# A change to a kernel

A Trainium2 kernel in raw Bass. Each change is traced through the code before it is run; then its result is given, and at the end why.

## The inputs

From the reference program:

~~~python
D_MODEL = 1024
BATCH = 1
SEQ = 512
DEPTH = 1
HGRN_HEADS = 4
HGRN_DK = 128
HGRN_DV = 128
HGRN_WIDTH = HGRN_HEADS * HGRN_DV
HGRN_CHUNK = 64
ATT_HEADS = 8
ATT_DH = 64
ATT_WIDTH = ATT_HEADS * ATT_DH
IDX_HEADS = 8
IDX_DIM = 64
TOPK_MAX = 256
Q_BLOCK = 128
N_BUCKETS = 32
MAX_DISTANCE = 128
MIX_WIDTH = HGRN_WIDTH + ATT_WIDTH
FFN_HIDDEN = -(-8 * D_MODEL // (3 * 256)) * 256
EPS = 1e-6
PROJ_SIZES = (HGRN_HEADS * HGRN_DK,
              HGRN_HEADS * HGRN_DK,
              HGRN_WIDTH,
              HGRN_WIDTH,
              ATT_WIDTH,
              ATT_WIDTH,
              ATT_WIDTH,
              IDX_HEADS * IDX_DIM,
              IDX_DIM,
              IDX_HEADS)
PROJ_TOTAL = sum(PROJ_SIZES)
PROJ_SPLITS = tuple(int(v) for v in np.cumsum(PROJ_SIZES)[:-1])
kernel_name = "hymba_hgrn2_dsa_sandwich_block"
_drawn_inputs = setup_inputs
def setup_inputs(seed: int = 0) -> dict:
    key = jax.random.key(seed)
    ks = jax.random.split(key, 14)
    f32 = jnp.float32
    n = lambda k, shape, s: jax.random.normal(k, shape, f32) * s
    return {
        "x": n(ks[0], (BATCH, SEQ, D_MODEL), 1.0),
        "w_in": n(ks[1], (DEPTH, D_MODEL, PROJ_TOTAL), D_MODEL ** -0.5),
        "lb_logits": n(ks[2], (DEPTH + 1, HGRN_HEADS * HGRN_DK), 0.5),
        "hgrn_gnorm": 1.0 + n(ks[3], (DEPTH, HGRN_DV), 0.1),
        "rel_bias": n(ks[4], (N_BUCKETS, ATT_HEADS), 0.5),
        "w_o": n(ks[5], (DEPTH, MIX_WIDTH, D_MODEL), MIX_WIDTH ** -0.5),
        "norm_pre_mix": 1.0 + n(ks[6], (DEPTH, D_MODEL), 0.1),
        "norm_post_mix": 1.0 + n(ks[7], (DEPTH, D_MODEL), 0.1),
        "norm_pre_ffn": 1.0 + n(ks[8], (DEPTH, D_MODEL), 0.1),
        "norm_post_ffn": 1.0 + n(ks[9], (DEPTH, D_MODEL), 0.1),
        "w_gate": n(ks[10], (DEPTH, D_MODEL, FFN_HIDDEN), D_MODEL ** -0.5),
        "w_up": n(ks[11], (DEPTH, D_MODEL, FFN_HIDDEN), D_MODEL ** -0.5),
        "w_down": n(ks[12], (DEPTH, FFN_HIDDEN, D_MODEL), FFN_HIDDEN ** -0.5),
    }
def setup_inputs(seed=0):
    import zlib
    import numpy as np
    out = dict(_drawn_inputs(seed))
    spreads = {}
    factors = {}
    for name, (base, spread) in spreads.items():
        noise = np.random.default_rng([zlib.crc32(name.encode()), seed]).standard_normal(out[name].shape)
        drawn = base * np.exp(spread * noise) if base else spread * noise
        out[name] = __import__('jax').numpy.asarray(drawn.astype(out[name].dtype))
    for name, factor in factors.items():
        out[name] = (out[name] * factor).astype(out[name].dtype)
    return out
~~~

## The kernel

This version passes the check below. Parts that the changes do not touch are left out, as marked.

~~~python
from contextlib import ExitStack
import numpy as np
import concourse.bass as bass
from concourse import mybir
P = 128
F32 = mybir.dt.float32
F32R = mybir.dt.float32r
U32 = mybir.dt.uint32
ALU = mybir.AluOpType
ACT = mybir.ActivationFunctionType
HEADS_A, DK = 4, 128
HEADS_B, DH = 8, 64
TOPK_MAX = 256
N_BUCKETS, MAX_DISTANCE = 32, 128
EPS = 1e-6
# ... lines 16 to 25 left out
def hymba_layer(nc, x, w_in, lb_logits, hgrn_gnorm, rel_bias, w_o, norm_pre_mix, norm_post_mix,
                norm_pre_ffn, norm_post_ffn, w_gate, w_up, w_down, onehot, out):
    _, S, D = x.shape
    F = w_gate.shape[2]
    TB = S // P
    KT = D // P
    FT = F // P
    W = HEADS_A * DK
    TOP = min(TOPK_MAX, S // 4)
    assert (S, D, W, TB, KT, FT, TOP) == (512, 1024, 512, 4, 8, 22, 128)
# ... lines 36 to 42 left out
    x2_d = nc.dram_tensor("x2_aside", [P, TB * D], F32, kind="Internal").ap()
# ... lines 44 to 50 left out
    for c in range(FT // 2):
        chunks += [("gate", c), ("up", c)]
    J_DN = len(chunks)
    chunks += [("down", c) for c in range(FT // 2)]
# ... lines 55 to 61 left out
    for g, (j, kind, c, m) in enumerate(groups):
# ... lines 63 to 72 left out
    TURN_LAG, PV_LAG = 3, 5
    unit_order = [(0, h) for h in range(HEADS_B - 2)] + [(1, h) for h in range(5)] + [(0, HEADS_B - 2), (0, HEADS_B - 1)]
    unit_order += [(1, h) for h in range(5, HEADS_B)] + [(b, h) for b in range(2, TB) for h in range(HEADS_B)]
    LAST_KEYS = unit_order.index((0, HEADS_B - 2))
    BESIDE = {len(groups) - 2: (4, range(4)), len(groups) - 1: (3, range(4, 9))}
    COPY_FIRST = (LAST_KEYS - 2, LAST_KEYS)
    SB = [j for j in range(J_FF + 4, J_DN)]
    NS = len(SB)
    S_HI = CH + 3 * 512
# ... lines 82 to 88 stand in the diff
    MID = NB
    with ExitStack() as ctx:
        def sb(name, shape, dt=F32):
            return ctx.enter_context(nc.sbuf_tensor(name, shape, dt))
        def sem(name):
            return ctx.enter_context(nc.semaphore(name))
        PS = ctx.enter_context(nc.psum_tensor("PS", [P, 8, 512], F32))
        with ExitStack() as low:
            hT_f = low.enter_context(nc.sbuf_tensor("hT_f", [P, 2 * KT * S], F32))
        hT_hi = sb("hT_hi", [P, KT, S], F32R)
        hT_lo = sb("hT_lo", [P, KT, S], F32R)
        with ExitStack() as low:
            W_f = low.enter_context(nc.sbuf_tensor("W_f", [P, 6, CH], F32))
# ... lines 102 to 106 left out
        N1, N2 = FT * 2 * S, 7936
# ... lines 108 to 110 left out
        with ExitStack() as low:
            low.enter_context(nc.sbuf_tensor("A1_front", [P, 6144], F32))
            QK = low.enter_context(nc.sbuf_tensor("QK", [P, 3, HEADS_B, S], F32R))
        with ExitStack() as low:
            low.enter_context(nc.sbuf_tensor("A1_most", [P, 18432], F32))
            w_x = low.enter_context(nc.sbuf_tensor("w_x", [P, 2, CH], F32R))
        ff_lo = sb("ff_lo", [P, FT, S], F32R)
# ... lines 118 to 129 left out
        ss = sb("ss", [P, 40])
        ms = sb("ms", [P, 40])
# ... lines 132 to 177 left out
        mixed, shared = A2[:, 5120:5632], A2[:, 5632:5888]
        fraw = [a1(f * S, S) for f in range(FT)]
        xsum = a1(4096, 2048).rearrange("p (k t) -> p k t", k=KT)
        SC = {1: A2[:, 6144:6400], 2: A2[:, 6400:6784], 3: A2[:, 6784:7296]}
        gain_out = A2[:, 6144:7168]
        raw_ikw = A2[:, 7296:7296 + KT * IKW]
        Bh = A2[:, 0:4096].rearrange("p (h c) -> p h c", h=HEADS_B)
        T_HI = {1: s_t[:, 0, :], 2: s_t[:, 1, :], 3: w_lo[:, 1, 0:1024], 4: A2_r[:, 5888:6912]}
        T_LO = {1: s_t[:, 2, :], 2: s_t[:, 3, :], 3: w_lo[:, 1, 1024:2048], 4: A2_r[:, 6912:7936]}
# ... lines 187 to 193 stand in the diff
        s_x = [sem(f"x_landed{t}") for t in range(TB)]
        s_gin = sem("gain_in_landed")
        s_ones = sem("row_of_ones")
        s_gps0 = sem("gain_in_psum")
        s_small = sem("small_landed")
        s_raw = [sem(f"raw_landed{i}") for i in range(2)]
        s_ikw = sem("ikw_raw_landed")
        s_raw_half = sem("first_w_half_landed")
        s_hi_half = sem("first_w_hi_half")
# ... lines 203 to 209 left out
        s_sqh = sem("square_of_last_half")
        s_ss = sem("sumsq_ready")
        s_rs = sem("rstd_ready")
        s_pool = sem("pool_chain")
        s_dve = sem("dve_chain")
# ... lines 215 to 280 left out
        s_fr = sem("ff_raw_ready")
# ... lines 282 to 302 left out
        s_dsum = sem("down_sums_ready")
        s_dhi = sem("down_hi_ready")
        s_dlo = sem("down_lo_ready")
        s_step = sem("down_step_done")
        s_acc = sem("first_sweep_products")
        s_u = sem("first_sweep_copied")
        s_join = sem("first_sweep_joined")
        s_go = sem("gain_out_landed")
        s_dn = sem("down_psum")
        s_fin = sem("final_ready")
# ... lines 313 to 325 left out
            n = (g - first_group["f"]) * KT - 6
            return range(min(max(n, 0), DOTS), min(max(n + KT, 0), DOTS))
        def level_bank(l, p):
            return 4 + 2 * (l % 2) + p
        def last_of_chunk(g):
            return g + 1 == len(groups) or groups[g + 1][0] != groups[g][0]
        def evacuated(eng, g):
            eng.wait_ge(s_ev[g % 4], g // 4 + 1)
        NORMS = [("in", t) for t in range(TB)] + [("hgrn", 0)]
        for t in range(TB):
            NORMS += [("mix", t), ("ffn", t)]
        NORMS += [("out", t) for t in range(TB)]
        def norm(kind, t):
            return NORMS.index((kind, t)) + 1
        def turned_to_sbuf(eng, u, copy):
            n = (unit_order[u][0] + 1) * P
            eng.wait_ge(s_ptp, u + 1)
            if u >= 2:
                eng.wait_ge(s_pv, u - 1)
            copy(PT[u % 2][:, 0:n], PS[:, 2 + u % 2, 0:n]).then_inc(s_pts[u % 2], 1)
        def used(eng, j):
            if j < J_WO:
                eng.wait_ge(s_proj, sum(g[0] <= j for g in groups))
# ... lines 349 to 412 left out
        def kept(c):
            if c < 4:
                rows = hT_f[:, 4096 * (c // 2) + 1024 * (c % 2):4096 * (c // 2) + 1024 * (c % 2 + 1)]
                return rows.rearrange("p (k n) -> p k n", k=2)[:, :, S // 2:S]
            return a1(11264 + S_HI + 512 * (c - 4), 512).rearrange("p (k n) -> p k n", k=2)
        def pieces(t):
            return t.rearrange("p (k n) -> p k n", n=256)
        def down_landed(eng, d):
            eng.wait_ge(s_dw[d % 4], sum(32 if STEPS[e][0] == "one" else 16 for e in range(d % 4, d + 1, 4)))
        def steps_done(eng, n):
            if n == NB:
                eng.wait_ge(s_acc, 4)
            else:
                eng.wait_ge(s_step, n - (n > NB))
        def sums_before(d):
            return sum(STEPS[e][0] != "all" for e in range(d + 1))
        def block_raw(n):
            return ring3(n).rearrange("p (k c) -> p k c", k=KT)
        def block_lo(n):
            return ring3_lo(n).rearrange("p (k c) -> p k c", k=KT)
        def block_hi(n):
            return s_w[:, n % 2 * S_HI:n % 2 * S_HI + CH].rearrange("p (k c) -> p k c", k=KT)
        def sums_raw(n):
            return W_f[:, SUMS[n % 2], 0:1536].rearrange("p (i k c) -> p i k c", i=3, k=4)
        def sums_lo_of(n):
# ... lines 438 to 469 left out
        def _(sp):
            for t in range(TB):
                if t == 2:
                    sp.dma_start(raw_view(0)[:, 0:4, :], raw_src(0)[:, 0:4, :]).then_inc(s_raw_half, 16)
                sp.dma_start(xin[:, t, :], x_d[t * P:(t + 1) * P, :]).then_inc(s_x[t], 16)
            sp.dma_start(raw_view(0)[:, 4:8, :], raw_src(0)[:, 4:8, :]).then_inc(s_raw[0], 16)
            sp.dma_start(lbt[:, :, :], lb_logits.rearrange("r (h p) -> p r h", p=P)).then_inc(s_small, 16)
            sp.dma_start(gn[:, :], hgrn_gnorm.rearrange("a p -> p a")).then_inc(s_small, 16)
            sp.dma_start(tab, rel_bias).then_inc(s_small, 16)
            sp.dma_start(oh_sb, onehot).then_inc(s_small, 16)
            sp.dma_start(far[:, :], rel_bias[N_BUCKETS - 1, :].partition_broadcast(P)).then_inc(s_far, 16)
            for j in range(1, J_FF + 4):
                if j == J_IKW:
                    sp.dma_start(raw_view(j), raw_src(j)).then_inc(s_ikw, 16)
                    continue
                if ring_of(j) >= 2:
                    sp.wait_ge(s_lo, j - 2 if j - 2 <= J_IKW else j - 1)
                sp.dma_start(raw_view(j), raw_src(j)).then_inc(s_raw[ring_of(j) % 2], 16)
            for n, j in enumerate(range(J_FF + 4, J_DN)):
                if n < 2:
                    sp.wait_ge(s_lo, j - 1)
                elif n == 2:
                    sp.wait_ge(s_gu, 8)
                else:
                    sp.wait_ge(s_gu2, 2 * (n - 2))
                sp.dma_start(view(ring3(n), j), raw_src(j)).then_inc(s_raw3[n % 3], 16)
            for d, (kind, c) in enumerate(STEPS):
                if d == 0:
                    sp.wait_ge(s_gu2, 2 * (NS - 2))
                elif d < 3:
                    sp.wait_ge(s_prod, 3 * (NS - 2 + d))
                elif d == 3:
                    sp.wait_ge(s_gu2, 2 * NS)
                else:
                    steps_done(sp, d - 3)
                x, y = [wd[(2 * c + k) * P:(2 * c + k + 1) * P, :] for k in range(2)]
                if kind == "one":
                    sp.dma_start(step_raw(d)[:, 0:D], x).then_inc(s_dw[d % 4], 16)
                    sp.dma_start(step_raw(d)[:, D:D + 512], y[:, 512:D]).then_inc(s_dw[d % 4], 16)
                elif kind == "two":
                    sp.dma_start(step_raw(d)[:, 0:D], y).then_inc(s_dw[d % 4], 16)
                else:
                    sp.dma_start(view(step_raw(d), J_DN + c), raw_src(J_DN + c)).then_inc(s_dw[d % 4], 16)
            for t in range(TB):
                for half in range(2):
                    c = slice(half * 512, (half + 1) * 512)
                    sp.wait_ge(s_fin, 2 * t + half + 1)
                    sp.dma_start(out_d[t * P:(t + 1) * P, c], x2[:, t, c]).then_inc(s_out, 16)
            sp.wait_ge(s_out, 16 * 2 * TB)
        @block.gpsimd
        def _(pool):
            n_chain = [0]
            def link(ins):
                n_chain[0] += 1
                ins.then_inc(s_pool, 1)
                pool.wait_ge(s_pool, n_chain[0])
            def inv_of(col):
                pool.tensor_tensor(rstd[:, col:col + 1], ms[:, col:col + 1], mhalf[:, 0:1], ALU.pow).then_inc(s_rs, 1)
            def inv_root(col, n, width):
                link(pool.tensor_scalar(ms[:, col:col + n], ss[:, col:col + n], 1.0 / width, EPS, ALU.mult, ALU.add))
                pool.tensor_tensor(rstd[:, col:col + n], ms[:, col:col + n], mhalf[:, 0:n], ALU.pow).then_inc(s_rs, 1)
            link(pool.memset(ident[:, :], 0.0))
            pool.affine_select(out=ident[:, :], in_=ident[:, :], compare_op=ALU.not_equal, fill=1.0, base=0,
                               pattern=[[-1, P]], channel_multiplier=1).then_inc(s_const, 1)
            link(pool.memset(mhalf[:, :], -0.5))
            for t in range(2):
                pool.wait_ge(s_ss, norm("in", t))
# ... lines 537 to 540 left out
            for t in range(2, TB):
                pool.wait_ge(s_ss, norm("in", t))
                inv_of(t)
            link(pool.memset(lmask[:, :, :, :], 1.0))
            for l, z in enumerate(LEVELS):
                for e, (first, step) in enumerate(((0, 1), (P - 1, -1))):
                    v = lmask[:, l, e, :].rearrange("p (n z) -> p n z", z=z)
                    link(pool.affine_select(out=v, in_=v, compare_op=ALU.is_ge, fill=0.0, base=first,
                                            pattern=[[-2 * z, 64 // z], [0, z]], channel_multiplier=step))
                    link(pool.affine_select(out=v, in_=v, compare_op=ALU.is_ge, fill=0.0, base=z - 1 - first,
                                            pattern=[[2 * z, 64 // z], [0, z]], channel_multiplier=-step))
            link(pool.memset(mirror[:, :], 0.0))
            link(pool.affine_select(out=mirror[:, :], in_=mirror[:, :], compare_op=ALU.not_equal, fill=1.0, base=1 - P,
                                    pattern=[[1, P]], channel_multiplier=1))
            link(pool.memset(M0[:, :], 0.0))
# ... lines 556 to 567 left out
            for i, z in enumerate(LEVELS):
                halves = DECAY[z].rearrange("p (n u) -> p n u", u=2)
                pool.tensor_tensor(DECAY[2 * z].unsqueeze(2), halves[:, :, 0:1], halves[:, :, 1:2], ALU.mult).then_inc(s_T, 1)
# ... lines 571 to 585 left out
            for a, gain in enumerate((norm_post_mix, norm_pre_ffn)):
                pool.dma_start(gain_mid[:, a, :], gain[0, :].partition_broadcast(P)).then_inc(s_mid, 16)
            pool.wait_ge(s_ss, norm("hgrn", 0))
            inv_root(16, 16, DK)
            pool.wait_ge(s_rs, norm("hgrn", 0))
# ... lines 591 to 610 left out
            for k in range(TB):
                pool.wait_ge(s_ss, norm("mix", k))
                inv_of(4 + k)
                pool.wait_ge(s_ss, norm("ffn", k))
                inv_of(8 + k)
            pool.wait_ge(s_x2, TB)
            pool.dma_start(x2_d, A2[:, 0:TB * D]).then_inc(s_x2s, 16)
            pool.wait_ge(s_gu2, 2 * NS)
            pool.dma_start(gain_out, norm_post_ffn[0, :].partition_broadcast(P)).then_inc(s_go, 16)
            pool.wait_ge(s_x2s, 16)
            steps_done(pool, NB)
            pool.dma_start(A2[:, 0:TB * D], x2_d).then_inc(s_x2r, 16)
            for t in range(TB):
                pool.wait_ge(s_ss, norm("out", t))
                inv_of(12 + t)
        @block.scalar
        def _(act):
            def split(j):
                raw_landed(act, j)
                slot_free(act, j)
                act.activation(w_split(j)[0], raw_view(j), ACT.Copy).then_inc(s_hi, 1)
            def turn_hi(n, banks, t):
                act.wait_ge(s_hps, n + 1)
                act.activation(hT_hi[:, :, t * P:(t + 1) * P],
                               PS[:, banks:banks + 2, :].rearrange("p a (k t) -> p (a k) t", t=P),
                               ACT.Copy).then_inc(s_hhi, 1)
            act.dma_start(gain_row, norm_pre_mix).then_inc(s_gin, 16)
            def square_in(t):
# ... lines 639 to 641 left out
                act.activation(ya[:, 0:D], xin[:, t, :], ACT.Square, accum_out=ss[:, t:t + 1]).then_inc(s_sq, 1)
                act.wait_ge(s_sq, t + 1)
                act.activation(ms[:, t:t + 1], ss[:, t:t + 1], ACT.Copy, scale=1.0 / D, bias=EPS).then_inc(s_ss, 1)
# ... lines 645 to 664 left out
            def evac(g, heads=(0, 1)):
# ... lines 666 to 670 left out
                if kind in ("iq", "aq"):
                    if kind == "aq":
                        act.wait_ge(s_o, TB)
                    for e in range(2):
                        scale = -DH ** -0.5 if kind == "aq" else 1.0
                        act.activation(QS[0:DH, 2 * h + e, :], ps[e * DH:(e + 1) * DH, :], ACT.Copy, scale=scale)
                        act.activation(QX[DH:P, 2 * h + e, :], ps[e * DH:(e + 1) * DH, :], ACT.Copy,
                                       scale=scale).then_inc(s_sth, 1)
# ... lines 679 to 722 left out
            def attend(i):
                if i in COPY_FIRST:
                    turned_to_sbuf(act, i - TURN_LAG, lambda o, p: act.activation(o, p, ACT.Copy))
                if i < UNITS:
# ... lines 727 to 729 left out
                    act.activation(Pb[i % 4][:, 0:n], Pb[i % 4][:, 0:n], ACT.Exp, bias=nm[:, i:i + 1], scale=-1.0,
                                   accum_out=sm[:, b * HEADS_B + h:b * HEADS_B + h + 1]).then_inc(s_ex, 1)
# ... lines 732 to 738 left out
            for g, (j, kind, c, m) in enumerate(groups):
# ... lines 740 to 771 left out
                if g in (G_YNORM + 1, G_YNORM + 2):
                    act.wait_ge(s_rs, norm("hgrn", 0))
                    for i in range(8 * (g - G_YNORM - 1), 8 * (g - G_YNORM)):
                        o = act.activation(ya[:, i * DK:(i + 1) * DK], ya[:, i * DK:(i + 1) * DK], ACT.Copy,
                                           scale=rstd[:, 16 + i:17 + i])
                    o.then_inc(s_yn, 1)
                if g == G_YNORM:
                    act.wait_ge(s_ya, TB)
                    for i in range(16):
# ... lines 781 to 783 left out
                        o = act.activation(junk[:, i % 8 * DK:(i % 8 + 1) * DK], ya[:, i * DK:(i + 1) * DK],
                                           ACT.Square, accum_out=ss[:, 16 + i:17 + i])
                    o.then_inc(s_ss, 1)
# ... lines 787 to 794 left out
            def mean_square(out, src, col):
                if n_squares[0]:
                    act.wait_ge(s_sqm, n_squares[0])
                act.activation(out, src, ACT.Square, accum_out=ss[:, col:col + 1]).then_inc(s_sqm, 1)
                n_squares[0] += 1
                act.wait_ge(s_sqm, n_squares[0])
                act.activation(ms[:, col:col + 1], ss[:, col:col + 1], ACT.Copy, scale=1.0 / D, bias=EPS).then_inc(s_ss, 1)
            def square_mix(k):
                act.wait_ge(s_wo, k + 1)
                mean_square(junk_mid, PS[:, 2 * k:2 * k + 2, :].rearrange("p a n -> p (a n)"), 4 + k)
            def square_x2(k):
                act.wait_ge(s_x2, k + 1)
                mean_square(junk_mid, x2[:, k, :], 8 + k)
# ... lines 808 to 820 left out
            def gate_sigmoid(f, bank):
                act.wait_ge(s_gu, 2 * (f // 2) * 2 + (f % 2) + 1)
                if f >= 2:
                    act.wait_ge(s_fr, f - 1)
# ... lines 825 to 834 left out
            def pass_on(n, step):
                y, z, f = S_BANKS[n % 2]
                to, of, scale = ((PS[:, f, 256:512], PS[:, y, 0:256], -1.0), (PS[:, f, 0:256], PS[:, f, 256:512], 1.0),
                                 (PS[:, z, 0:256], PS[:, f, 256:512], -1.0))[step]
                act.wait_ge(s_prod, 3 * n + step + 1)
                act.activation(to, of, ACT.Copy, scale=scale).then_inc(s_seed, 1)
            def columns_of_step_hi(d):
# ... lines 842 to 844 left out
                else:
                    act.wait_ge(s_dsum, sums_before(d))
# ... lines 847 to 854 left out
                else:
                    steps_done(act, d - 2)
                n = 1536 if kind == "two" else CH
                act.activation(step_hi(d)[:, 0:n], step_raw(d)[:, 0:n], ACT.Copy).then_inc(s_dhi, 1)
            def rows_of_step_hi(d):
# ... lines 860 to 864 left out
                elif d >= 3:
                    steps_done(act, d - 2)
# ... lines 867 to 870 left out
                elif kind == "two":
                    act.wait_ge(s_dsum, sums_before(d))
                    act.activation(rows_hi(d)[:, 0:768], a1(2 * c * S + 256, 768), ACT.Copy).then_inc(s_fhi, 1)
                else:
                    act.wait_ge(s_fr, 2 * c + 2)
# ... lines 876 to 890 left out
            for n in range(NS):
# ... lines 892 to 899 left out
                if n == 1:
                    act.wait_ge(s_fr, 4)
# ... lines 902 to 906 left out
                if n % 2:
                    act.wait_ge(s_cut, n)
                    act.wait_ge(s_gu2, 2 * n)
                    if n > 1:
                        act.wait_ge(s_fr, n + 3)
# ... lines 912 to 914 left out
                if n + 1 < NS:
                    if n:
                        act.wait_ge(s_gu2, 2 * n)
                    last_hi(n + 1)
                act.wait_ge(s_p7, n + 1)
                if n:
                    act.wait_ge(s_cut, n)
                act.activation(shared, PS[:, S_BANKS[n % 2][0], 256:512], ACT.Copy).then_inc(s_p7s, 1)
            columns_of_step_hi(1)
            pass_on(NS - 1, 2)
            rows_of_step_hi(1)
            for d in range(2, ND):
                if d <= MID:
                    rows_of_step_hi(d)
                    columns_of_step_hi(d)
                else:
                    columns_of_step_hi(d)
                    rows_of_step_hi(d)
                if d == MID + 1:
                    act.wait_ge(s_acc, 1)
                    for t in range(2):
                        act.activation(first_sum[:, 512 * t:512 * (t + 1)], PS[:, 2 * t, :], ACT.Copy).then_inc(s_u, 1)
# ... lines 937 to 956 stand in the diff
            def link(ins):
                n_chain[0] += 1
                ins.then_inc(s_dve, 1)
                dve.wait_ge(s_dve, n_chain[0])
            def split(j):
                dve.wait_ge(s_hi, j + 1)
                hi, lo = w_split(j)
                dve.tensor_tensor(lo, raw_view(j), hi.bitcast(F32), ALU.subtract).then_inc(s_lo, 1)
# ... lines 965 to 969 left out
            def scale_in(t):
                dve.wait_ge(s_rs, norm("in", t))
                dve.scalar_tensor_tensor(out=xin[:, t, :], in0=xin[:, t, :], scalar=rstd[:, t:t + 1], in1=gain_in,
                                         op0=ALU.mult, op1=ALU.mult).then_inc(s_hx, 1)
# ... lines 974 to 997 left out
            link(dve.tensor_tensor(lbw[:, 0, :], lbt[:, 0, :], lbt[:, 1, :], ALU.max))
# ... lines 999 to 1003 left out
            link(dve.tensor_tensor(lbw[:, 3, :], lbw[:, 1, :], lbw[:, 2, :], ALU.add))
            link(dve.reciprocal(lbw[:, 3, :], lbw[:, 3, :]))
            link(dve.tensor_tensor(lbw[:, 4, :], lbw[:, 1, :], lbw[:, 3, :], ALU.mult))
            link(dve.tensor_scalar(lbw[:, 5, :], lbw[:, 4, :], -1.0, 1.0, ALU.mult, ALU.add))
            def silu_mul(g):
# ... lines 1009 to 1012 left out
                dve.tensor_tensor(dst, PS[:, g % 4, :], dst, ALU.mult).then_inc(s_ev[g % 4], 1)
            def topk_round(r):
# ... lines 1015 to 1017 left out
                link(dve.max(top8[:, :], SC[b]))
                link(dve.match_replace(SC[b], top8[:, :], SC[b], TAKEN))
                if k == 15:
                    dve.tensor_scalar(SC[b], SC[b], 0.5 * (FUTURE + TAKEN), CLOSED, ALU.is_gt,
                                      ALU.mult).then_inc(s_mask, 1)
# ... lines 1023 to 1042 left out
            def later_states():
                dve.wait_ge(s_T, len(LEVELS))
                dve.wait_ge(s_st0, 1)
                for c in range(1, TB - 1):
                    dve.wait_ge(s_kv, c + 1)
                    for h in range(HEADS_A):
                        own = slice(h * P, (h + 1) * P)
                        o = dve.scalar_tensor_tensor(out=St[:, c, own], in0=St[:, c - 1, own], scalar=eB[:, h, c:c + 1],
                                                     in1=PS[:, 4 + c, own], op0=ALU.mult, op1=ALU.add)
# ... lines 1052 to 1061 left out
            def y_gate():
                for h in range(HEADS_A):
                    evacuated(dve, first_group["g"] + h)
                for t in range(TB):
                    dve.wait_ge(s_yt, t + 1)
                    v = gT.rearrange("p (h t) -> p h t", t=S)[:, :, t * P:(t + 1) * P]
                    dve.scalar_tensor_tensor(out=v, in0=PS[:, 4 + t, :].rearrange("p (h t) -> p h t", t=P),
                                             scalar=gn[:, 0:1], in1=v, op0=ALU.mult, op1=ALU.mult).then_inc(s_yg, 1)
            def stack_lo(g, heads=(0, 1)):
# ... lines 1071 to 1074 left out
                scale = -DH ** -0.5 if kind == "aq" else 1.0
                for e in heads[:1] if kind == "ikw" else heads:
# ... lines 1077 to 1083 left out
                    for t in outs[:1] if kind == "aq" else outs:
                        o = dve.scalar_tensor_tensor(out=t, in0=p, scalar=scale, in1=hi, op0=ALU.mult,
# ... lines 1086 to 1095 left out
            def advance(l):
                if l == 0:
                    for h in range(HEADS_A):
                        evacuated(dve, first_group["q"] + h)
                    dve.tensor_tensor(A, qT, bT, ALU.mult).then_inc(s_adv, 1)
# ... lines 1101 to 1108 left out
                dve.tensor_tensor(late_half, late_half, half_before.to_broadcast([P, 1024 // z, z]), ALU.mult)
                for e in range(2):
# ... lines 1111 to 1115 left out
                    o = dve.tensor_tensor(early_half, early_half,
                                          half_after.to_broadcast([P, HEADS_A * TB // 2, 64 // z, z]), ALU.mult)
# ... lines 1118 to 1126 left out
            def y_norm_b(b):
                u = slice(8 * b, 8 * b + 8)
                dve.wait_ge(s_ex, ended(b))
                link(dve.reciprocal(rs[:, u], sm[:, u]))
# ... lines 1131 to 1133 left out
                dve.tensor_tensor(yb[b % 2].rearrange("p (h d) -> p h d", d=DH),
                                  PS[:, 4 + b % 2, :].rearrange("p (h d) -> p h d", d=DH),
                                  rs[:, u].unsqueeze(2).to_broadcast([P, HEADS_B, DH]), ALU.mult).then_inc(s_yb, 1)
# ... lines 1137 to 1155 left out
            for g, (j, kind, _, m) in enumerate(groups):
# ... lines 1157 to 1166 left out
                for u in indexer_beside(g):
                    b, h = u // 8 + 1, u % 8
                    n = (b + 1) * P
                    if u == 0:
                        dve.wait_ge(s_iwp, 1)
                        dve.tensor_scalar(iw[:, :, :], PS[:, 6, 0:TB * HEADS_B].rearrange("p (t h) -> p t h", t=TB),
                                          HEADS_B ** -0.5 * DH ** -0.5, None, ALU.mult).then_inc(s_iws, 1)
                        dve.wait_ge(s_iws, 1)
                    dve.wait_ge(s_rl, u + 1)
                    if h == 0:
                        o = dve.tensor_scalar(SC[b], rl[u % 3][:, 0:n], iw[:, b, h:h + 1], None, ALU.mult)
                    else:
                        dve.wait_ge(s_sc, u)
                        o = dve.scalar_tensor_tensor(out=SC[b], in0=rl[u % 3][:, 0:n], scalar=iw[:, b, h:h + 1],
                                                     in1=SC[b], op0=ALU.mult, op1=ALU.add)
# ... lines 1182 to 1201 left out
                if g == first_group["q"] - 1:
                    for h in range(HEADS_A):
                        evacuated(dve, first_group["f"] + h)
                        o = dve.tensor_scalar(hb(bT, h), hb(kT, h), lbw[:, 5, h:h + 1], lbw[:, 4, h:h + 1],
                                              ALU.mult, ALU.add)
                    link(o)
                    for e in range(2):
                        o = dve.tensor_scalar(chunks_of(kT, e), in_row_order(bT, e), -1.0, 1.0, ALU.mult, ALU.add)
# ... lines 1210 to 1229 left out
            def add_mix(k):
                dve.wait_ge(s_ss, norm("mix", k))
                link(dve.tensor_tensor(scr[k], PS[:, 2 * k:2 * k + 2, :].rearrange("p a n -> p (a n)"),
                                       gain_mid[:, 0, :], ALU.mult))
                dve.wait_ge(s_rs, norm("mix", k))
                dve.scalar_tensor_tensor(out=x2[:, k, :], in0=scr[k], scalar=rstd[:, 4 + k:5 + k],
                                         in1=x2[:, k, :], op0=ALU.mult, op1=ALU.add).then_inc(s_x2, 1)
            def norm_x2(k):
                dve.wait_ge(s_rs, norm("ffn", k))
                dve.wait_ge(s_x2, k + 1)
                dve.scalar_tensor_tensor(out=scr[k], in0=x2[:, k, :], scalar=rstd[:, 8 + k:9 + k],
                                         in1=gain_mid[:, 1, :], op0=ALU.mult, op1=ALU.mult).then_inc(s_hx, 1)
# ... lines 1242 to 1257 left out
            def silu(f, bank):
                dve.wait_ge(s_fs, f + 1)
                dve.tensor_tensor(sig[f % 2], PS[:, bank, :], sig[f % 2], ALU.mult).then_inc(s_si, 1)
                dve.wait_ge(s_si, f + 1)
            def ff_mul(f, bank):
                dve.wait_ge(s_gu, 4 * (f // 2) + 2 + f % 2 + 1)
                dve.tensor_tensor(fraw[f], PS[:, bank, :], sig[f % 2], ALU.mult).then_inc(s_fr, 1)
# ... lines 1265 to 1270 left out
            def row_sums():
                r1, r2, r4 = [tiles_of(T_RAW[i]) for i in (1, 2, 4)]
                dve.wait_ge(s_xs, 1)
                link(dve.tensor_tensor(r1, late_rows(0), early(0), ALU.subtract))
# ... lines 1275 to 1281 left out
            def block_sums(n):
# ... lines 1283 to 1290 left out
                link(dve.tensor_tensor(own[:, 0:2], corner, w[:, 0:4, P:2 * P].unsqueeze(1).to_broadcast([P, 2, 4, P]),
# ... lines 1292 to 1295 left out
            def columns_lo(n, i):
# ... lines 1297 to 1299 left out
                c = slice(i * P, (i + 1) * P)
# ... lines 1301 to 1305 left out
            def cut(n):
                dve.wait_ge(s_gu2, 2 * n + 1)
                dve.wait_ge(s_p7s, n + 1)
                if n and n % 2 == 0:
                    dve.wait_ge(s_fr, n + 4)
# ... lines 1311 to 1313 left out
            def take(n):
                first = results_of(n)[0]
                if n % 2 == 0:
                    dve.wait_ge(s_fs, n + 5)
                    link(dve.tensor_tensor(halves(sig[0]), first, halves(sig[0]), ALU.mult))
                    dve.wait_ge(s_fs, n + 6)
                    dve.tensor_tensor(sig[1], mixed, sig[1], ALU.mult).then_inc(s_free, 1)
                    dve.wait_ge(s_free, n // 2 + 1)
                else:
                    dve.wait_ge(s_gu2, 2 * n + 2)
                    dve.tensor_tensor(halves(fraw[n + 3]), first, halves(sig[0]), ALU.mult).then_inc(s_fr, 1)
                    dve.tensor_tensor(fraw[n + 4], mixed, sig[1], ALU.mult).then_inc(s_fr, 1)
# ... lines 1326 to 1332 stand in the diff
                dve.tensor_tensor(p[:, 1], own[:, 0], p[:, 0], ALU.subtract).then_inc(s_row, 1)
            def step_sums(d):
                kind, c = STEPS[d]
                down_landed(dve, d)
                q = step_raw(d).rearrange("p (q n) -> p q n", q=4)
                if kind == "one":
                    link(dve.tensor_tensor(q[:, 2], q[:, 2], q[:, 1], ALU.add))
                    dve.tensor_tensor(q[:, 1], q[:, 0], q[:, 1], ALU.add)
                    dve.tensor_tensor(q[:, 3], q[:, 2], q[:, 0], ALU.add).then_inc(s_dsum, 1)
                else:
                    p = pair_raw(c)
                    dve.tensor_tensor(pieces(q[:, 2]), kept(c), pieces(q[:, 0]), ALU.add)
                    dve.tensor_tensor(p[:, 1], p[:, 1], p[:, 2], ALU.add).then_inc(s_dsum, 1)
# ... lines 1346 to 1362 left out
            def join_first_sweep():
                one, three = [[x[:, 512 * t:512 * (t + 1)] for t in range(2)] for x in (first_sum, third_sum)]
                dve.wait_ge(s_acc, 2)
                for t in range(2):
                    dve.wait_ge(s_u, t + 1)
                    dve.tensor_tensor(one[t], PS[:, 1 + 2 * t, :], one[t], ALU.add).then_inc(s_join, 1)
                dve.wait_ge(s_acc, 3)
                for t in range(2):
                    dve.wait_ge(s_join, t + 1)
                    dve.tensor_tensor(PS[:, 4 + 2 * t, :], PS[:, 4 + 2 * t, :], one[t], ALU.add).then_inc(s_join, 1)
                dve.wait_ge(s_acc, 4)
                for t in range(2):
                    dve.tensor_tensor(PS[:, 1 + 2 * t, :], PS[:, 5 + 2 * t, :], one[t], ALU.subtract).then_inc(s_join, 1)
                for t in range(2):
                    dve.wait_ge(s_join, 5 + t)
                    dve.wait_ge(s_u, 3 + t)
                    dve.tensor_tensor(PS[:, 5 + 2 * t, :], PS[:, 5 + 2 * t, :], three[t],
                                      ALU.subtract).then_inc(s_join, 1)
# ... lines 1381 to 1398 left out
            for n in range(NS):
# ... lines 1400 to 1402 left out
                    cut(n - 1)
                if n + 1 < NS:
                    columns_lo(n + 1, 0)
                    sums_lo(n + 1)
                else:
                    step_sums(1)
                    columns_of_step_lo(0)
                if n:
# ... lines 1411 to 1417 stand in the diff
                    rows_of_step_lo(0)
            columns_of_step_lo(1)
            rows_of_step_lo(1)
            cut(NS - 1)
            take(NS - 1)
            step_sums(2)
            for d in range(2, MID):
                rows_of_step_lo(d)
# ... lines 1426 to 1431 stand in the diff
            join_first_sweep()
            for d in range(MID + 1, ND):
                if d + 1 < ND and STEPS[d + 1][0] == "two":
                    step_sums(d + 1)
                columns_of_step_lo(d)
# ... lines 1437 to 1453 stand in the diff
                    dve.scalar_tensor_tensor(out=x2[:, t, c], in0=o[:, c], scalar=rstd[:, 12 + t:13 + t],
                                             in1=x2[:, t, c], op0=ALU.mult, op1=ALU.add).then_inc(s_fin, 1)
        @block.tensor
        def _(pe):
            def passes(k, lhs, rhs, out, first, last):
                for n, (a, b) in enumerate(((0, 1), (1, 0), (0, 0))):
                    o = pe.matmul(out, lhs[a], rhs[b], start=(first and n == 0), stop=(last and n == 2))
                return o
# ... lines 1462 to 1585 left out
            for half in range(2):
                o = pe.matmul(PS[:, 2 + half, :], pick_last, gain_in_last[:, half * 512:(half + 1) * 512], start=True, stop=True)
# ... lines 1588 to 1592 left out
            def first_rows(half, m, w, x):
                for k in range(4 * half, 4 * half + 4):
                    pe.matmul(PS[:, m, 0:S // 2], w[:, k, m * P:(m + 1) * P], x[:, k, 0:S // 2],
                              start=(half == 0 and x is hT_hi and w is first_hi and k == 0),
                              stop=(half == 1 and x is hT_lo and k == KT - 1))
# ... lines 1598 to 1691 left out
            def row_block(j, k0, acts, t, first, last, kks=(0, 1)):
                w = w_split(j)
                for kk in kks:
                    k = k0 + kk
                    for half in range(2):
                        o = passes(k, [x[:, t * P:(t + 1) * P] for x in acts(k)],
                                   [x[:, kk, half * 512:(half + 1) * 512] for x in w],
                                   PS[:, 2 * t + half, :], first and kk == 0, last and kk == 1)
# ... lines 1700 to 1745 left out
            for j in range(J_FF, J_FF + 4):
                pe.wait_ge(s_lo, j + 1)
                for m in range(2):
                    if j == J_FF + 2:
                        pe.wait_ge(s_t4, 3)
                    elif j == J_FF + 3:
                        pe.wait_ge(s_fr, m + 1)
                    feature_group(w_split(j), m, P, GATE_UP_BANKS[j][m], S // 2 if j < J_FF + 2 else 0, S, s_gu)
            def block_product(n, i, fresh=False):
# ... lines 1755 to 1760 left out
                else:
                    k0, c = {1: (0, slice(0, P)), 2: (4, slice(0, P)), 3: (0, slice(P, 2 * P)), 4: (4, slice(P, 2 * P))}[i]
# ... lines 1763 to 1769 left out
                for k in range(4):
                    for p, (a, b) in enumerate(((0, 1), (1, 0), (0, 0))):
# ... lines 1772 to 1775 left out
            for n in range(NS):
# ... lines 1777 to 1779 left out
                elif n >= 2:
                    pe.wait_ge(s_fr, n + 2)
# ... lines 1782 to 1794 left out
            def step_product(d, i, start=False, tiles=(0, 1)):
                kind, c = STEPS[d]
                if kind == "one":
                    row, col = {1: (2, 0), 5: (0, 1), 6: (3, 3), 7: (1, 2)}[i]
                    lo = (pieces(row_sums_of(A2_r, c))[:, row] if row < 2 else pieces(rows_lo(d))[:, row - 2])
                else:
                    row, col = {2: (1, 0), 3: (0, 1), 4: (2, 2)}[i]
                    lo = pieces(pair_lo(c))[:, 1 + row]
                hi = pieces(rows_hi(d))[:, row]
                w = [x[:, 512 * col:512 * (col + 1)] for x in (step_hi(d), step_lo(d))]
                bank = {1: 0, 2: 0, 3: 1, 4: 4, 5: 5, 6: 1, 7: 4}[i]
                for t in tiles:
                    for p, (a, b) in enumerate(((0, 1), (1, 0), (0, 0))):
                        o = pe.matmul(PS[:, bank + 2 * t, :], (hi, lo)[a][:, t * P:(t + 1) * P], w[b],
                                      start=(start and p == 0), stop=(p == 2), skip_group_check=True)
                return o
            def step_rows(d, t, ks=(0, 1), some=(0, 1)):
                c = STEPS[d][1]
                w = [view(x, J_DN + c) for x in (step_hi(d), step_lo(d))]
                x = [x.rearrange("p (f n) -> p f n", f=2) for x in (rows_hi(d), pair_lo(c))]
                for k in ks:
                    for half in some:
                        for p, (a, b) in enumerate(((0, 1), (1, 0), (0, 0))):
                            o = pe.matmul(PS[:, 2 * t + half, :], x[a][:, k, t * P:(t + 1) * P],
                                          w[b][:, k, half * 512:(half + 1) * 512], start=False,
                                          stop=(p == 2), skip_group_check=True)
                return o
            def step_ready(d):
                pe.wait_ge(s_dlo, d + 1)
                pe.wait_ge(s_flo, d + 1)
            step_ready(0)
            pe.wait_ge(s_free, NS // 2)
            step_product(0, 7, True)
# ... lines 1828 to 1831 left out
            step_product(0, 5, True)
            step_product(0, 1, True, (0,))
            pe.wait_ge(s_fr, FT - 1)
            step_product(0, 1, True, (1,))
            step_product(0, 6, True).then_inc(s_step, 1)
            for d in range(1, NB - 1):
                step_ready(d)
                for i in (7, 5, 1, 6):
                    o = step_product(d, i)
                o.then_inc(s_step, 1)
            step_ready(NB - 1)
            for i in (1, 6, 7, 5):
                step_product(NB - 1, i).then_inc(s_acc, 1)
            step_ready(MID)
            for half, wait, n in ((0, s_u, 0), (1, s_join, 4)):
                for t in range(TB):
# ... lines 1848 to 1869 stand in the diff
        'norm_pre_ffn', 'norm_post_ffn', 'w_gate', 'w_up', 'w_down']
_OUTS = [((1, 512, 1024), 'float32')]
def kernel(**inputs):
    import numpy as _np
    import concourse.bacc as _bacc
    from concourse import mybir as _mybir
    from concourse.bass_utils import run_bass_kernel_spmd as _run
    nc = _bacc.Bacc("TRN2", target_bir_lowering=False, num_devices=1)
# ... lines 1878 to 1886 left out
    for i, (shape, dtype) in enumerate(_OUTS):
# ... lines 1888 to 1893 left out
~~~

## The check

Each version is built for the chip and then run in the instruction-level simulator with its race detector on. The run must end, and the outputs must be finite and agree with the reference within bounds. A version can fail by a data race, a semaphore race, a deadlock, NaN or inf, wrong values, a read of memory that it has not written, or a refusal by the build. The simulator fills memory that was never written with NaN and refuses most reads of bytes that still belong to an earlier tile.

## Change 1, to the kernel above

~~~diff
--- before.py
+++ after.py
@@ -82,7 +82,7 @@
     S_BANKS = ((4, 5, 6), (1, 2, 3))
     Y_A_AT = {23 + 2 * h: h for h in range(HEADS_A)}
     TURN_BANK = (4, 6, 4, 2)
-    NB = 8
+    NB = 10
     STEPS = [("one", c) for c in range(NB)] + [("all", NB)] + [("two", c) for c in range(NB)]
     STEPS += [("all", c) for c in range(NB + 1, FT // 2)]
     ND = len(STEPS)
@@ -187,7 +187,7 @@
         T_RAW = {1: a1(20480, 1024), 2: a1(21504, 1024), 3: a1(2048, 1024), 4: A2[:, 6912:7936]}
         RING = (0, 1, 4)
         SUMS = (3, 2)
-        fin = hT_f[:, 0:4 * D].rearrange("p (s n) -> p s n", s=2)
+        squares, fin = hT_f[:, 0:4 * D], hT_f[:, 4 * D:8 * D].rearrange("p (t n) -> p t n", t=TB)
         first_sum, third_sum = hT_f[:, 6144:7168], hT_f[:, 7168:8192]
         junk = a1(18432, 1024)
         junk_mid = a1(10240, 1024)
@@ -937,20 +937,24 @@
                     for t in range(2):
                         act.wait_ge(s_join, 3 + t)
                         act.activation(third_sum[:, 512 * t:512 * (t + 1)], PS[:, 4 + 2 * t, :], ACT.Copy).then_inc(s_u, 1)
-            for t in range(TB - 1):
+            def square_half(t, half, n):
+                col = 2 * t + half
+                act.activation(squares[:, col * 512:(col + 1) * 512], PS[:, col, :], ACT.Square,
+                               accum_out=ss[:, 28 + col:29 + col]).then_inc(s_sqh, 1)
+                act.wait_ge(s_sqh, n)
+            steps_done(act, MID + 1)
+            for t in (2, 3):
+                square_half(t, 1, 2 * t - 3)
+                act.activation(ms[:, 30 + t:31 + t], ss[:, 29 + 2 * t:30 + 2 * t], ACT.Copy, scale=1.0 / D,
+                               bias=EPS).then_inc(s_sqh, 1)
+            for t in range(2):
                 act.wait_ge(s_dn, t + 1)
-                mean_square(fin[:, t % 2, 0:D], PS[:, 2 * t:2 * t + 2, :].rearrange("p a n -> p (a n)"), 12 + t)
-            t = TB - 1
-            for half in range(2):
-                act.wait_ge(s_dn, t + half + 1)
-                act.activation(fin[:, t % 2, half * 512:(half + 1) * 512], PS[:, 2 * t + half, :], ACT.Square,
-                               accum_out=ss[:, 32 + half:33 + half]).then_inc(s_sqh, 1)
-                act.wait_ge(s_sqh, 2 * half + 1)
-                if half == 0:
-                    act.activation(ms[:, 32:33], ss[:, 32:33], ACT.Copy, scale=1.0 / D, bias=EPS).then_inc(s_sqh, 1)
-                else:
-                    act.activation(ms[:, 12 + t:13 + t], ss[:, 33:34], ACT.Identity, scale=1.0 / D,
-                                   bias=ms[:, 32:33]).then_inc(s_ss, 1)
+                mean_square(squares[:, t * D:(t + 1) * D], PS[:, 2 * t:2 * t + 2, :].rearrange("p a n -> p (a n)"), 12 + t)
+            for t in (2, 3):
+                act.wait_ge(s_dn, t + 1)
+                square_half(t, 0, t + 3)
+                act.activation(ms[:, 12 + t:13 + t], ss[:, 28 + 2 * t:29 + 2 * t], ACT.Identity, scale=1.0 / D,
+                               bias=ms[:, 30 + t:31 + t]).then_inc(s_ss, 1)
         @block.vector
         def _(dve):
             n_chain = [0]
@@ -1326,7 +1330,7 @@
             def ff_row_sums(c):
                 if c == 0:
                     dve.wait_ge(s_x2s, 16)
-                dve.wait_ge(s_fr, 2 * c + 2)
+                dve.wait_ge(s_fr, FT if c >= 8 else 2 * c + 2)
                 p = pair_raw(c)
                 own = pieces(row_sums_of(A2, c))
                 link(dve.tensor_tensor(own, p[:, 0:2][:, ::-1], p[:, 1:4:2][:, ::-1], ALU.subtract))
@@ -1411,7 +1415,7 @@
                     take(n - 1)
                 if n + 1 < NS:
                     columns_lo(n + 1, 1)
-                if n % 2 == 0 and n // 2 < NB:
+                if n % 2 == 0 and n // 2 < 8:
                     ff_row_sums(n // 2)
                 if n + 2 == NS:
                     step_sums(0)
@@ -1426,6 +1430,8 @@
                 if d + 1 < MID:
                     step_sums(d + 1)
                 columns_of_step_lo(d)
+                if d in (4, 6):
+                    ff_row_sums(6 + d // 2)
             rows_of_step_lo(MID)
             columns_of_step_lo(MID)
             step_sums(MID + 1)
@@ -1437,17 +1443,19 @@
                 rows_of_step_lo(d)
             dve.wait_ge(s_x2r, 16)
             dve.wait_ge(s_go, 16)
+            steps_done(dve, MID + 1)
+            dve.wait_ge(s_join, 8)
+            dve.wait_ge(s_dsum, sums_before(ND - 1))
+            for t in (2, 3):
+                link(dve.tensor_tensor(fin[:, t, 512:D], PS[:, 2 * t + 1, :], gain_out[:, 512:D], ALU.mult))
             for t in range(TB):
-                o = fin[:, t % 2, D:2 * D]
-                if t < TB - 1:
-                    dve.wait_ge(s_ss, norm("out", t))
+                o = fin[:, t, :]
+                dve.wait_ge(s_dn, t + 1)
+                if t < 2:
                     link(dve.tensor_tensor(o, PS[:, 2 * t:2 * t + 2, :].rearrange("p a n -> p (a n)"), gain_out,
                                            ALU.mult))
                 else:
-                    for half in range(2):
-                        c = slice(half * 512, (half + 1) * 512)
-                        dve.wait_ge(s_sqh, 2 * half + 1)
-                        link(dve.tensor_tensor(o[:, c], PS[:, 2 * t + half, :], gain_out[:, c], ALU.mult))
+                    link(dve.tensor_tensor(o[:, 0:512], PS[:, 2 * t, :], gain_out[:, 0:512], ALU.mult))
                 dve.wait_ge(s_rs, norm("out", t))
                 for half in range(2):
                     c = slice(half * 512, (half + 1) * 512)
@@ -1848,22 +1856,21 @@
                     pe.wait_ge(wait, n + t + 1)
                     o = step_rows(MID, t, (0, 1), (half,))
             o.then_inc(s_step, 1)
-            for d in range(MID + 1, MID + 1 + NB):
+            for d in range(MID + 1, ND - 3):
                 step_ready(d)
                 for i in (2, 4, 3):
                     o = step_product(d, i)
                 o.then_inc(s_step, 1)
-            step_ready(ND - 2)
             for t in range(2):
-                step_rows(ND - 2, t)
-            step_ready(ND - 1)
+                for d in range(ND - 3, ND):
+                    if t == 0:
+                        step_ready(d)
+                    for i in (2, 3):
+                        o = step_product(d, i, tiles=(t,))
+                o.then_inc(s_dn, 1)
             for t in range(2):
-                step_rows(ND - 1, t).then_inc(s_dn, 1)
-            step_rows(ND - 2, 2)
-            step_rows(ND - 1, 2).then_inc(s_dn, 1)
-            for half in range(2):
-                for d in (ND - 2, ND - 1):
-                    o = step_rows(d, TB - 1, (0, 1), (half,))
+                for d in range(ND - 3, ND):
+                    o = step_product(d, 4, tiles=(t,))
                 o.then_inc(s_dn, 1)
     return nc
 _INS = ['x', 'w_in', 'lb_logits', 'hgrn_gnorm', 'rel_bias', 'w_o', 'norm_pre_mix', 'norm_post_mix',
~~~

### Trace

1. Hunks in order.
- H1: `NB` 8 → 10. `STEPS` becomes "one" at d=0..9, "all" at d=10 (`MID`), "two" at d=11..20; `range(11, 11)` adds nothing, so ND=21 (before: 19).
- H2: `squares` = `hT_f[:, 0:4096]`; `fin` = `hT_f[:, 4096:8192]` as [P,4,1024].
- H3 (ACT): new `square_half`; early squares of banks 5 and 7 after `steps_done(act, MID + 1)`; bank pairs 0-1 and 2-3 after `s_dn`; banks 4 and 6 last. Touches `ss`, `ms`, `s_sqh`, `s_ss`.
- H4 (DVE): `ff_row_sums` waits `s_fr` ≥ 22 for c ≥ 8.
- H5 (DVE): in-loop row sums limited to c < 8.
- H6 (DVE): `ff_row_sums(8)` at d=4, `ff_row_sums(9)` at d=6.
- H7 (DVE): new waits on `s_step`, `s_join`, `s_dsum`; early products from banks 5 and 7; the final loop waits `s_dn` where it waited `s_ss` and `s_sqh`.
- H8 (PE): "two" loop d=11..17; tail d=18..20 per tile, four `s_dn` increments.

2. `s_step` count. Increments: d=0 gives 1, d=1..8 give 9, d=9 increments `s_acc` four times, MID gives 10, d=11..17 give 17. `steps_done(n)` for n>10 waits n−1. SP at d=20 waits `steps_done(17)` = 16. ACT at d=20 waits `steps_done(act, 18)` = 17, which d=17 supplies. `steps_done(MID + 1)` = 10, met by the MID step. Every wait is reachable.

3. Other counts. `s_dn` reaches 4, and the largest wait is `t + 1` = 4. `s_dsum`: `sums_before(20)` = 20. DVE calls `step_sums` for 0, 1, 2, then 3..9 in the loop, then 11, then 12..20: 10 + 10 = 20. `s_join` totals 8. `s_sqh`: t=2 waits 1, then the copy makes 2; t=3 waits 3, then 4; the late halves wait `t + 3` = 5 and 6 and are the fifth and sixth increments. `s_ss` gets out-norm increments in order t=0,1,2,3, matching `norm("out", t)`. No deadlock from these.

4. Column indices. `square_half(2,1)` has col=5, `ss` column 33, read as `29 + 2*t` = 33; `ms` column 32. t=3: col=7, `ss` 35, `ms` 33. Late halves: col=4 and 6, `ss` 32 and 34, read as `28 + 2*t`; bias `ms[:, 30+t]` = 32, 33. All are below 40 and each is written before its read, the bias behind the later `s_sqh` ≥ 5 wait.

5. Are banks 5 and 7 final after the MID step? The bank map sends product 2 to 0+2t, 3 to 1+2t, 4 to 4+2t, so "two" steps write banks 0, 2, 1, 3, 4, 6 only. Banks 5 and 7 take their last PE write in `step_rows(MID, t, ..., (1,))`, and no "all" step follows now. The early read sees complete sums, and PE's later writes go to other banks.

6. Does `fin` overwrite live data? `fin[:, 2]` is `hT_f` 6144:7168 = `first_sum`, and `fin[:, 3]` is 7168:8192 = `third_sum`. Their last readers increment `s_join`; `dve.wait_ge(s_join, 8)` closes this. `kept(2)` and `kept(3)` lie in 4096:6144, read by `step_sums`; `dve.wait_ge(s_dsum, sums_before(ND - 1))` closes that too.

7. Does `squares` overwrite live data? `kept(0)` lies in 0:1024 and `kept(1)` in 1024:2048. Early squares write columns 2560:3072 and 3584:4096, clear of both. Squares into 0:2048 follow `s_dn` ≥ 1, hence `step_ready(20)`, hence DVE's `columns_of_step_lo(20)`, long after `step_sums(11)` and `step_sums(12)`. Whether a hi or lo buffer aliases 2048:4096 is in lines left out.

8. `kept(8)` and `kept(9)`. S_HI = CH + 1536; the definition of CH is left out, and `block_hi` views it as 8 × 256 = 2048. Then `kept(c)` starts at 14848 + 512·(c−4): c=8 at 16896, c=9 at 17408, ending 17920, below `junk` at 18432. The writer of `kept` and `row_sums_of` are left out, so their extents for c=8, 9 stay unchecked. `ff_row_sums(8)` and `(9)` come before `rows_of_step_lo(8)` and `(9)`, and `s_fr` ≥ 22 is met after `take(NS - 1)`.

9. Waits removed by H7: `dve.wait_ge(s_ss, norm("out", t))` for t<3 and `dve.wait_ge(s_sqh, 2 * half + 1)` for t=3. Each made DVE's PSUM read follow ACT's read of the same bank. What orders the two now?

10. Trip t=0. PE increments `s_dn` to 1. ACT passes `act.wait_ge(s_dn, t + 1)` and issues Square on `PS[:, 0:2, :]`, all 128 partitions; the wait on `s_sqm` inside `mean_square` was met long before. DVE passes `dve.wait_ge(s_dn, t + 1)` at the same increment and issues `tensor_tensor` on `PS[:, 0:2, :]`. DVE's waits before this read are `s_x2r`, `s_go`, `s_step`, `s_join`, `s_dsum`, `s_dve`, `s_dn`; none is raised by this ACT Square. The wait on `s_rs`, which does depend on ACT through `s_ss`, comes after the read. ACT waits on nothing from this DVE read either.

11. Is read against read a fault? The Trainium skill, "PSUM — Partial Sum Buffer", states that two engines on one bank × quadrant at once raise `PSUM_COLLISION`, a ScalarE read with a VectorE read included, and that colliding readers mostly get wrong data. Both operands cover banks 0 and 1 on all four quadrants, and both are released by one increment. This is an unordered bank conflict.

12. Remaining trips. t=1: DVE has waited `s_rs` for norm 0 only, so ACT's Square on banks 2-3 and DVE's read of them both hang on `s_dn` ≥ 2, unordered. t=2: bank 4 under `s_dn` ≥ 3; t=3: bank 6 under `s_dn` ≥ 4; same pattern.

13. Early reads of banks 5 and 7. ACT reads them after `columns_of_step_hi(20)` and `rows_of_step_hi(20)`; DVE reads them after its lo steps for d=20, which follow those hi steps at best. Neither engine waits for the other's read: DVE never waits `s_sqh` now. So this pair is also unordered, and it comes before step 10 in time. DVE's last write of these banks (`s_join` 7, 8) is ordered before ACT's read through PE's MID waits up to `n + t + 1` = 8.

14. PE tail against readers. After `s_dn` = 1 PE writes banks 2, 3, then 4, then 6, each different from the banks released by the previous increment. No PE-against-reader conflict. All matmuls have `start=False` with `skip_group_check=True`; the d=0 products, with `start=True`, set the bits on every bank, so they accumulate.

15. Weighing. Counts, indices and buffer reuse close, and the arithmetic looks intended to be right. The missing order between ACT and DVE on the same PSUM banks holds on every schedule, first on banks 5 and 7, then at each `s_dn` value. The printed lines do not show whether the detector flags two readers; if it does not, the version could pass, subject to the unseen extents in step 8. The forecast is a PSUM bank conflict between ScalarE and VectorE.

Verdict before the run: it fails with a data race (chance of passing: 27 in 100).

### Result

The version failed with a data race.

~~~text
PsumBankConflict: PSUM bank conflict (core 0): DVE READ(PS) and the earlier Activation READ(PS) both use PSUM bank 5, partitions 0-31, and nothing orders them: the earlier instruction is Activation instruction #480 and engine DVE is only synchronized with Activation instructions through #479.
Prior Instruction I-1519 : ACT Activation wait:S[down_step_done]>=10 out=[dt.float32@hT_f_set+2560:[[8192, 128], [1, 512]], dt.float32@ss_set+33:[[40, 128], [1, 1]]] in=[dt.float32@PS_set+2560:[[4096, 128], [1, 512]], 0, 1, 0] func=ActivationFunctionType.Square  update:S[square_of_last_half]++1
Current Instruction I-3061 : DVE TensorTensor wait:S[down_sums_ready]>=20 out=[dt.float32@hT_f_set+6656:[[8192, 128], [1, 512]]] in=[dt.float32@PS_set+2560:[[4096, 128], [1, 512]], dt.float32@A2_set+6656:[[7936, 128], [1, 512]]] op=AluOpType.mult  update:S[dve_chain]++1
~~~

## Trying a fix

Step 13 found this pair: Activation #480, I-1519, and DVE I-3061 both read bank 5, with DVE synchronized only through #479. Steps 10 and 12 name the same slip at the later bank reads. DVE must wait for the matching ACT square at every read.

~~~diff
--- before.py
+++ after.py
@@ -1448,4 +1448,5 @@
             dve.wait_ge(s_dsum, sums_before(ND - 1))
             for t in (2, 3):
+                dve.wait_ge(s_sqh, 2 * t - 3)
                 link(dve.tensor_tensor(fin[:, t, 512:D], PS[:, 2 * t + 1, :], gain_out[:, 512:D], ALU.mult))
             for t in range(TB):
@@ -1453,7 +1454,9 @@
                 dve.wait_ge(s_dn, t + 1)
                 if t < 2:
+                    dve.wait_ge(s_ss, norm("out", t))
                     link(dve.tensor_tensor(o, PS[:, 2 * t:2 * t + 2, :].rearrange("p a n -> p (a n)"), gain_out,
                                            ALU.mult))
                 else:
+                    dve.wait_ge(s_sqh, t + 3)
                     link(dve.tensor_tensor(o[:, 0:512], PS[:, 2 * t, :], gain_out[:, 0:512], ALU.mult))
                 dve.wait_ge(s_rs, norm("out", t))
~~~

Counts 1, 3, 5 and 6 of s_sqh cover the squares of banks 5, 7, 4 and 6, and s_ss covers both earlier bank pairs. ACT needs no later DVE result for these squares, so no deadlock follows. Later s_sqh increments are ordered behind the counted ones. Remaining risk is a wrong value or an overlap in the left-out lines that the first message hid; a pass is likely. Chance of passing: 87 in 100.

The patched version passed the check.

The pass bears out the cause for the version as a whole; it was not run on a chip. The patch cures the fault and gives up the overlap of the two reads. The first cause says that DVE "must wait for the matching ACT square"; an order with ACT waiting for DVE's read would do too. For t < 2, `s_ss` also waits for the small `ACT.Copy`; `s_sqm` rides on the Square itself. No wait was tested alone.

## Why change 1 failed

The rule is from the Trainium skill, "PSUM — Partial Sum Buffer": two engines on one bank × quadrant at once collide, read against read included. In the passing kernel `dve.wait_ge(s_ss, norm("out", t))` and `dve.wait_ge(s_sqh, 2 * half + 1)` ordered the reads; the change removed both. On a chip an overlap would raise status 1004 and could return wrong data; not run.

The trace in hindsight. Step 13 decided it: it named banks 5 and 7 and the missing `s_sqh` wait, and placed that pair first in time. Step 9 gave the removed waits, step 11 the rule.

The first run settles step 15's doubt: the detector flags two readers. It stopped before the pairs of steps 10 and 12, so no run shows those alone; the patched version orders them as well. Steps 7 and 8 leaned on left-out lines (aliases of 2048:4096, `CH`, the writer of `kept`). The patched version leaves `NB`, `kept` and `squares` as they are and passes, so those extents hold in the simulator.

To carry over. When a change moves ACT's and DVE's reads of a PSUM bank onto the same producer semaphore, check that one reader still waits on an increment that follows the other's read: two readers of one bank × quadrant need an order.
